# A change to a kernel

A Trainium2 kernel in raw Bass. Each change is traced through the code before it is run; then its result is given, and at the end why.

## The inputs

From the reference program:

~~~python
D_MODEL = 1024
BATCH = 1
SEQ = 256
DEPTH = 2
DEC_BATCH = 8
DEC_SEQ = 16
PAST_LEN = 512
CHUNK = 64
QBLK = 128
N_MIXERS = 2
N_MLA = (DEPTH + 1) // 2
N_RET = DEPTH // 2
MLA_HEADS = D_MODEL // 128
QK_NOPE = 128
QK_ROPE = 64
V_HEAD = 128
Q_LORA = 3 * D_MODEL // 8
KV_LORA = D_MODEL // 4
MLA_SCALE = (QK_NOPE + QK_ROPE) ** -0.5
RET_HEADS = 4
RET_DK = D_MODEL // RET_HEADS
RET_DV = 2 * D_MODEL // RET_HEADS
FFN_DIM = 256 * ((8 * D_MODEL // 3 + 255) // 256)
EPS = 1e-6
ROPE_THETA = 10000.0
kernel_name = 'mla_retention_macaron_stream_step'
_drawn_inputs = setup_inputs
def setup_inputs(seed: int = 0) -> dict:
    key = jax.random.key(seed)
    ks = iter(jax.random.split(key, 40))
    D, F = D_MODEL, FFN_DIM
    def nrm(shape, scale=1.0):
        return jax.random.normal(next(ks), shape, jnp.float32) * scale
    def gain(shape):
        return 1.0 + 0.01 * jax.random.normal(next(ks), shape, jnp.float32)
    return {
        'x_prompt': nrm((BATCH, SEQ, D)),
        'x_sample': nrm((DEC_BATCH, DEC_SEQ, D)),
        'cache_ckv': nrm((N_MLA, DEC_BATCH, PAST_LEN, KV_LORA)),
        'cache_kpe': nrm((N_MLA, DEC_BATCH, PAST_LEN, QK_ROPE)),
        'state_ret': nrm((N_RET, DEC_BATCH, RET_HEADS, RET_DK, RET_DV)),
        'norm_ffn1': gain((DEPTH, D)),
        'w_ffn1_gate': nrm((DEPTH, D, F), D ** -0.5),
        'w_ffn1_up': nrm((DEPTH, D, F), D ** -0.5),
        'w_ffn1_down': nrm((DEPTH, F, D), F ** -0.5),
        'norm_mix': gain((DEPTH, D)),
        'w_dq': nrm((N_MLA, D, Q_LORA), D ** -0.5),
        'q_norm': gain((N_MLA, Q_LORA)),
        'w_uq': nrm((N_MLA, Q_LORA, MLA_HEADS * (QK_NOPE + QK_ROPE)), Q_LORA ** -0.5),
        'w_dkv': nrm((N_MLA, D, KV_LORA + QK_ROPE), D ** -0.5),
        'kv_norm': gain((N_MLA, KV_LORA)),
        'w_uk': nrm((N_MLA, KV_LORA, MLA_HEADS, QK_NOPE), KV_LORA ** -0.5),
        'w_uv': nrm((N_MLA, KV_LORA, MLA_HEADS, V_HEAD), KV_LORA ** -0.5),
        'w_o_mla': nrm((N_MLA, MLA_HEADS * V_HEAD, D), (MLA_HEADS * V_HEAD) ** -0.5),
        'w_ret_in': nrm((N_RET, D, 2 * RET_HEADS * RET_DK + 2 * RET_HEADS * RET_DV), D ** -0.5),
        'ret_gn': gain((N_RET, RET_HEADS * RET_DV)),
        'w_ret_out': nrm((N_RET, RET_HEADS * RET_DV, D), (RET_HEADS * RET_DV) ** -0.5),
        'norm_ffn2': gain((DEPTH, D)),
        'w_ffn2_gate': nrm((DEPTH, D, F), D ** -0.5),
        'w_ffn2_up': nrm((DEPTH, D, F), D ** -0.5),
        'w_ffn2_down': nrm((DEPTH, F, D), F ** -0.5),
        'norm_final': gain((D,)),
    }
def setup_inputs(seed=0):
    import zlib
    import numpy as np
    out = dict(_drawn_inputs(seed))
    spreads = {}
    factors = {'norm_ffn1': 6.905,
     'norm_mix': 3.635,
     'q_norm': 8.0,
     'kv_norm': 5.83,
     'ret_gn': 64.0,
     'norm_ffn2': 21.911,
     'norm_final': 31.365}
    for name, (base, spread) in spreads.items():
        noise = np.random.default_rng([zlib.crc32(name.encode()), seed]).standard_normal(out[name].shape)
        drawn = base * np.exp(spread * noise) if base else spread * noise
        out[name] = jnp.asarray(drawn.astype(out[name].dtype))
    for name, factor in factors.items():
        out[name] = (out[name] * factor).astype(out[name].dtype)
    return out
~~~

## The kernel

This version passes the check below. Parts that the changes do not touch are left out, as marked.

~~~python
import math
from contextlib import ExitStack
import concourse.bass as bass
import numpy as np
from concourse import mybir
from concourse.alu_op_type import AluOpType as ALU
F32 = mybir.dt.float32
F32R = mybir.dt.float32r
ACT = mybir.ActivationFunctionType
AX = mybir.AxisListType
P = 128
D_MODEL, SEQ, DEPTH, DEC_BATCH, DEC_SEQ, PAST_LEN = 1024, 256, 2, 8, 16, 512
# ... lines 13 to 15 left out
RET_HEADS = 4
RET_DK, RET_DV = D_MODEL // RET_HEADS, 2 * D_MODEL // RET_HEADS
# ... lines 18 to 20 left out
T = SEQ + DEC_BATCH * DEC_SEQ
TT = T // P
# ... lines 23 to 38 left out
def stream_kernel(nc, a, out):
    ctx = ExitStack()
    with ctx:
        def sb(name, shape, dt=F32, where=ctx):
            return where.enter_context(nc.sbuf_tensor(name, shape, dt))
# ... lines 44 to 49 left out
        def sem(name):
            if name not in sems:
                sems[name] = ctx.enter_context(nc.semaphore(name))
            return sems[name]
# ... lines 54 to 57 left out
        WH = sb("WH", [P, 2, SLOT], F32R)
        WL = sb("WL", [P, 2, SLOT], F32R)
# ... lines 60 to 62 left out
        rsb = sb("rsb", [P, T + TT])
# ... lines 64 to 67 left out
        bank = [ctx.enter_context(nc.psum_tensor(f"bank{i}", [P, 512], F32)) for i in range(8)]
# ... lines 69 to 94 left out
        def split_hi(act, c, s, turn, width):
# ... lines 96 to 98 left out
            for dst, src in cuts(s, width):
                ins = act.activation(dst(WH), src, ACT.Copy)
            ins.then_inc(hi_done, 1)
        def split_lo(dve, c, s, width):
            dve.wait_ge(hi_done, c + 1)
            for dst, src in cuts(s, width):
                ins = dve.tensor_tensor(dst(WL), src, dst(WH).bitcast(F32), ALU.subtract)
# ... lines 106 to 118 left out
        def norm_sums_pool(pool, s, base=0):
            pool.wait_ge(sem(f"x_ready{s}"), base + 1)
            pool.tensor_tensor(acc[:, :], X[:, 0, :], X[:, 0, :], ALU.mult).then_inc(sem("acc"), 1)
            with pool.Fori(1, KD) as m:
                pool.wait_ge(sem(f"x_ready{s}"), m + (base + 1))
                pool.wait_ge(sem("acc"), m + KD * s)
                pool.tensor_tensor(sq[:, 0, :], tile(X, m), tile(X, m), ALU.mult).then_inc(sem("sq"), 1)
# ... lines 126 to 140 left out
        def norm_root_act(act, s, columns=slice(0, T + TT)):
            act.wait_ge(sem("var_done"), 2 * s + 2)
            act.activation(rsb[:, columns], var[:, columns], ACT.Sqrt).then_inc(sem("rs"), 1)
        XH_SPLIT = KD // 2
        def start_sp(sp, ffn):
# ... lines 146 to 148 left out
            for half in range(2):
                cols = slice(half * D_MODEL // 2, (half + 1) * D_MODEL // 2)
                for t, src in enumerate(x_tiles):
                    sp.dma_start(xtok[:, t, cols], src[:, cols]).then_inc(sem(f"xtok_in{half}"), 16)
                row = 0
                for name, li in GAINS if half == 0 else []:
                    src = a[name][li] if li is not None else a[name]
                    src = src.rearrange("(k p) -> k p", p=P)
                    sp.dma_start(grow[row:row + src.shape[0], :], src).then_inc(sem("gain_in"), 16)
                    row += src.shape[0]
            ffn.load_gate(sp, 0, 1)
        def start_pe(pe):
# ... lines 161 to 163 left out
            for k in range(KD):
                if k % XH_SPLIT == 0:
                    pe.wait_ge(sem(f"xtok_in{k // XH_SPLIT}"), 16 * TT)
# ... lines 167 to 201 left out
        class Ffn:
# ... lines 203 to 216 left out
            def load_gate(self, sp, i, j):
                cols = bass.ds((2 * i + j) * P, P)
                load(sp, self.c0 + j + 2 * i, (self.c0 + j) % 2, [((0, KD * P), self.wg[:, :, cols]),
                                                                  ((KD * P, 2 * KD * P), self.wu[:, :, cols])])
            def sp(self, sp):
                first = 1 if self.c0 == 0 else 0
# ... lines 223 to 225 left out
                with sp.Fori(0, KD) as m:
                    for j in (0, 1):
                        c = self.c1 + j + 2 * m
                        k0, k1 = j * HALF, j * HALF + HALF // 2
                        cols = bass.ds(m * P, P)
# ... lines 231 to 233 left out
            def pe(self, pe):
                def gate_pair(i, first):
                    for j in (0, 1):
                        s = (self.c0 + j) % 2
                        pe.wait_ge(lo_done, self.c0 + j + 2 * i + 1)
                        for part, ps in ((0, gate_ps[j]), (1, up_ps[j])):
                            if not first:
                                pe.wait_ge(self.act_done if part else self.scaled, 2 * i + (self.n0 + j - 1))
                            def w(W, k):
                                at = (part * KD + k) * P
# ... lines 244 to 275 left out
            def act(self, act):
                def gate_pair(i, widths):
                    for j in (0, 1):
# ... lines 279 to 283 left out
                        act.activation(tile(AH, n), au[:, j, :], ACT.Copy).then_inc(self.ah_done, 1)
# ... lines 285 to 309 left out
            def dve(self, dve):
                def gate_pair(i, widths):
                    for j in (0, 1):
# ... lines 313 to 316 left out
                        dve.tensor_tensor(gs[:, j, :], gate_ps[j][:, 0:T], rsb[:, 0:T], ALU.mult).then_inc(self.scaled, 1)
                        dve.wait_ge(self.silu_done, n + (self.n0 + 1))
                        dve.wait_ge(multiplied, c + 1)
                        dve.tensor_tensor(au[:, j, :], up_ps[j][:, 0:T], si[:, j, :], ALU.mult).then_inc(self.act_done, 1)
                        split_lo(dve, c + 2, (self.c0 + j) % 2, widths[j])
                        dve.wait_ge(self.ah_done, n + (self.n0 + 1))
                        dve.tensor_tensor(tile(AL, n), au[:, j, :], tile(AH, n).bitcast(F32), ALU.subtract).then_inc(self.al_done, 1)
# ... lines 324 to 333 left out
                def down_pair(i, widths):
                    for q in (0, 1):
# ... lines 336 to 341 left out
                        last = isinstance(m, int) and m == KD - 1
# ... lines 343 to 357 left out
        def gain_y(act, m):
            act.wait_ge(sem(f"x_ready{N_NORMS - 1}"), m + 1)
            act.activation(gs[:, m % 2, :], X[:, m, :], ACT.Copy, scale=gain(FINAL_GAIN + m)).then_inc(sem("y_gained"), 1)
# ... lines 361 to 367 left out
        def take_y(act, m):
            act.wait_ge(sem("y_turned"), m + 1)
            act.activation(ytok[:, :, m * P:(m + 1) * P],
                           gate_ps[m % 2][:, 0:T].rearrange("p (t n) -> p t n", n=P), ACT.Copy).then_inc(sem("y_taken"), 1)
# ... lines 372 to 374 left out
        def end_act(act):
# ... lines 376 to 378 left out
            act.activation(ytok[:, 1, :], ytok[:, 1, :], ACT.Copy, scale=rsb[:, T + 1:T + 2]).then_inc(sem("y_done1"), 1)
        def end_dve(dve):
# ... lines 381 to 383 left out
            for t in (0, 2):
                dve.tensor_scalar(ytok[:, t, :], ytok[:, t, :], rsb[:, T + t:T + t + 1], None, ALU.mult).then_inc(sem("y_done0"), 1)
        def end_sp(sp):
            for t in range(TT):
# ... lines 388 to 390 left out
                sp.dma_start(dst, ytok[:, t, :]).then_inc(sem("stored"), 16)
# ... lines 392 to 438 left out
        class Mla:
# ... lines 440 to 450 left out
            def sp(self, sp):
# ... lines 452 to 455 left out
                first, second = (0, KD * P), (KD * P, 2 * KD * P)
# ... lines 457 to 471 left out
            def sp_attention(self, sp):
                sp.wait_ge(multiplied, self.c0 + 7)
                sp.wait_ge(sem("m_rope"), 3 + 3 * 4)
                for b in range(DEC_BATCH):
                    if b == NCB:
                        for t in range(TT):
                            sp.wait_ge(sem("m_tok"), t + 1)
                            for o, n, lo, hi in (("ckv", KV_LORA, 0, KV_LORA), ("kpe", ROPE, KV_LORA, LR)):
# ... lines 480 to 483 left out
                                sp.dma_start(dst, tok[:, t, lo:hi]).then_inc(sem("stored"), 16)
# ... lines 485 to 565 left out
            def pe_prompt(self, pe):
# ... lines 567 to 603 left out
                def scores(h):
# ... lines 605 to 611 left out
                    at = 0
# ... lines 613 to 620 left out
                def turn(h):
                    pe.wait_ge(sem("m_pr"), 2 * (h + 1))
                    if h < 2:
                        pe.wait_ge(sem("m_tok"), TT)
# ... lines 625 to 629 left out
                def mix(h):
# ... lines 631 to 636 left out
                    at = 0
# ... lines 638 to 667 left out
            def pe_sample(self, pe):
# ... lines 669 to 707 left out
                def mix(b):
# ... lines 709 to 711 left out
                    for t in range(KV):
                        for k in range(NC + 1):
                            lhs = cc[:, b % NCB, k, t * P:(t + 1) * P] if k < NC else tok[:, TT - 1, t * P:(t + 1) * P]
# ... lines 715 to 727 left out
                for i, ps in enumerate(down_ps):
# ... lines 729 to 734 left out
            def act(self, act):
                for q in range(3):
# ... lines 737 to 740 left out
                    for t in ((0, 1), (2,), ())[q]:
                        act.wait_ge(sem("m_proj"), t + 1)
                        act.activation(cqh[:, t, :], cq[:, t, :], ACT.Copy, scale=gain(Q_GAIN + t)).then_inc(sem("m_cqh"), 1)
# ... lines 744 to 748 left out
                for i, ps in enumerate((gate_ps[0], gate_ps[1], up_ps[0], up_ps[1])):
                    act.wait_ge(sem("m_wukT"), i + 1)
                    act.activation(wukT[:, 2 * i:2 * i + 2, :].rearrange("p h n -> p (h n)"), ps[:, :], ACT.Copy).then_inc(sem("m_wukT_out"), 1)
                act.wait_ge(sem("m_rope"), 3 + 3 * 4)
                for i, ps in enumerate((down_ps[0], down_ps[1], norm_ps, misc_ps)):
                    act.wait_ge(sem("m_val"), i + 1)
                    act.activation(val[:, i // 2, (i % 2) * 512:(i % 2 + 1) * 512], ps[:, :], ACT.Copy).then_inc(sem("m_val_out"), 1)
                for t in range(TT):
                    act.wait_ge(sem("m_tok_turned"), t + 1)
                    act.activation(tok[:, t, :], down_ps[t % 2][:, 0:LR], ACT.Copy).then_inc(sem("m_tok"), 1)
                def sample_queries(i):
                    act.wait_ge(sem("m_qlat"), i + 1)
                    ps = (gate_ps[0], gate_ps[1], up_ps[0], up_ps[1])[i]
                    for t in range(KV):
                        act.activation(lat[:, t, :, 2 * i:2 * i + 2, :].rearrange("p b e q -> p e b q"),
                                       ps[:, t * 2 * P:(t + 1) * 2 * P].rearrange("p (e b q) -> p e b q", e=2, b=DEC_BATCH),
                                       ACT.Copy).then_inc(sem("m_lat"), 1)
                for i in range(MLA_HEADS + 3):
# ... lines 767 to 769 left out
                    if i < MLA_HEADS:
# ... lines 771 to 773 left out
                        act.activation(kn[:, i % 2, :], gate_ps[i % 2][:, 0:SEQ], ACT.Copy).then_inc(sem("m_kn"), 1)
                    h = i - 3
                    if h >= 0:
                        act.wait_ge(sem("m_mixed"), h + 1)
                        act.activation(XH[:, h, 0:SEQ], (norm_ps, misc_ps)[h % 2][:, 0:SEQ], ACT.Copy).then_inc(sem("m_oh"), 1)
                    h = i - 2
                    if 0 <= h < MLA_HEADS:
# ... lines 781 to 783 left out
                        act.activation(prT[:, h % 2, :], down_ps[h % 2][:, 0:SC], ACT.Copy).then_inc(sem("m_prT"), 1)
                    h = i - 1
                    if 0 <= h < MLA_HEADS:
# ... lines 787 to 789 left out
                        at = 0
                        for blk in range(NP):
                            n = (blk + 1) * QBLK
                            act.activation(pr[:, h % 2, at:at + n], up_ps[h % 2][:, at:at + n], ACT.Exp,
                                           bias=stat[:, h % 2, 2 + blk:3 + blk], scale=MLA_SCALE,
                                           accum_out=stat[:, h % 2, 4 + blk:5 + blk]).then_inc(sem("m_exp"), 1)
                            at += n
                for i in range(DEC_BATCH + 2):
                    b = i - 2
                    if 0 <= b < DEC_BATCH:
# ... lines 800 to 802 left out
                        act.activation(psT[:, b % 2, PAST], down_ps[1][:, :], ACT.Copy).then_inc(sem("m_psT"), 1)
                        act.activation(psT[:, b % 2, NEW], norm_ps[:, 0:P], ACT.Copy).then_inc(sem("m_psT"), 1)
                    b = i - 1
                    if 0 <= b < DEC_BATCH:
                        act.wait_ge(sem("m_snegmax"), b + 1)
                        act.wait_ge(sem("m_zero"), b + 1)
                        act.activation(ps_[:, b % 2, PAST], up_ps[1][:, :], ACT.Exp, bias=stat[:, b % 2, 2:3], scale=MLA_SCALE,
                                       accum_out=stat[:, b % 2, 4:5]).then_inc(sem("m_sexp"), 1)
                        at = PAST_LEN + b * DEC_SEQ
                        act.activation(ps_[:, b % 2, at:at + DEC_SEQ], down_ps[0][:, 0:DEC_SEQ], ACT.Exp,
                                       bias=stat[:, b % 2, 2:3], scale=MLA_SCALE,
                                       accum_out=stat[:, b % 2, 5:6]).then_inc(sem("m_sexp"), 1)
                    b = i
                    if b < DEC_BATCH:
                        for t in range(KV):
# ... lines 818 to 820 left out
                            act.activation(kt[:, b % 2, t, :], gate_ps[t][:, :], ACT.Copy).then_inc(sem("m_kt_act"), 1)
                for i in range(2):
                    act.wait_ge(sem("m_vout"), i + 1)
                    act.activation(XH[:, 4 * i:4 * i + 4, SEQ:T], down_ps[i][:, :].rearrange("p (h n) -> p h n", h=4),
                                   ACT.Copy).then_inc(sem("m_oh"), 1)
                for q in range(7, 6 + KD // 2):
                    self.look_act(act, q)
                act.wait_ge(sem("stored"), 16 * 2 * TT)
# ... lines 829 to 833 left out
            def dve(self, dve):
# ... lines 835 to 837 left out
                def root(ss, name, n):
                    dve.wait_ge(sem(ss), 1)
                    dve.tensor_scalar(var[:, 0:T], norm_ps[:, 0:T], 1.0 / n, EPS, ALU.mult, ALU.add).then_inc(sem(name), 1)
                    dve.wait_ge(sem(name), 1)
                    dve.reciprocal(var[:, 0:T], var[:, 0:T]).then_inc(sem(name), 1)
                for q in range(3):
                    for part in range(2):
# ... lines 845 to 848 left out
                        dve.tensor_tensor(targets[t], (gate_ps, up_ps)[part][q % 2][:, 0:T], rsb[:, 0:T], ALU.mult)\
                           .then_inc(sem("m_proj"), 1)
                    self.look_dve(dve, q)
                    for t in ((0, 1), (2,), ())[q]:
                        dve.wait_ge(sem("m_cqh"), t + 1)
                        dve.scalar_tensor_tensor(cql[:, t, :], cq[:, t, :], gain(Q_GAIN + t), cqh[:, t, :].bitcast(F32),
                                                 ALU.mult, ALU.subtract).then_inc(sem("m_cql"), 1)
                def turned_by_sin(n):
# ... lines 857 to 861 left out
                    dve.tensor_tensor(pe_sin[:, :], misc_ps[:, 0:T], msin, ALU.mult).then_inc(sem("m_turn_read"), 1)
                turned_by_sin(0)
                dve.wait_ge(sem("m_rq"), 1)
                for g in range(4):
                    q = 3 + g
                    for part in range(3):
# ... lines 868 to 871 left out
                        dve.tensor_tensor(dst, (gate_ps, up_ps, down_ps)[part][q % 2][:, 0:T], rq[:, :], ALU.mult)\
# ... lines 873 to 878 left out
                    if g == 1:
                        dve.wait_ge(sem("m_rkv"), 1)
                        for t in range(KV):
                            dve.scalar_tensor_tensor(ckvT[:, t, :], ckv[:, t, :], gain(KV_GAIN + t), rkv[:, :],
                                                     ALU.mult, ALU.mult).then_inc(sem("m_ckvT"), 1)
                self.look_dve(dve, 6)
                for i in range(MLA_HEADS + 3):
                    h = i - 3
                    if h >= 0:
                        dve.wait_ge(sem("m_oh"), h + 1)
                        dve.tensor_tensor(XL[:, h, 0:SEQ], (norm_ps, misc_ps)[h % 2][:, 0:SEQ], XH[:, h, 0:SEQ].bitcast(F32),
                                          ALU.subtract).then_inc(sem("m_ol"), 1)
                    h = i - 1
                    if 0 <= h < MLA_HEADS:
                        dve.wait_ge(sem("m_scores"), h + 1)
                        at = 0
                        for blk in range(NP):
                            n = (blk + 1) * QBLK
                            dve.tensor_reduce(stat[:, h % 2, blk:blk + 1], up_ps[h % 2][:, at:at + n], AX.X, ALU.max)\
                               .then_inc(sem("m_max"), 1)
                            at += n
                        dve.wait_ge(sem("m_max"), 2 * (h + 1))
                        dve.tensor_scalar(stat[:, h % 2, 2:4], stat[:, h % 2, 0:2], -MLA_SCALE, None, ALU.mult)\
# ... lines 902 to 905 left out
                        at = 0
                        for blk in range(NP):
                            n = (blk + 1) * QBLK
                            dve.tensor_scalar(pr[:, h % 2, at:at + n], pr[:, h % 2, at:at + n], stat[:, h % 2, 6 + blk:7 + blk],
                                              None, ALU.mult).then_inc(sem("m_pr"), 1)
                            at += n
                for i in range(DEC_BATCH + 2):
                    b = i - 1
                    if 0 <= b < DEC_BATCH:
# ... lines 915 to 921 left out
                        dve.tensor_scalar(st[:, 2:3], st[:, 3:4], -MLA_SCALE, None, ALU.mult).then_inc(sem("m_snegmax"), 1)
# ... lines 923 to 927 left out
                        dve.tensor_scalar(ps_[:, b % 2, :], ps_[:, b % 2, :], st[:, 7:8], None, ALU.mult).then_inc(sem("m_ps"), 1)
# ... lines 929 to 940 left out
                for i in range(2):
                    dve.wait_ge(sem("m_oh"), MLA_HEADS + i + 1)
                    dve.tensor_tensor(XL[:, 4 * i:4 * i + 4, SEQ:T], down_ps[i][:, :].rearrange("p (h n) -> p h n", h=4),
                                      XH[:, 4 * i:4 * i + 4, SEQ:T].bitcast(F32), ALU.subtract).then_inc(sem("m_ol"), 1)
# ... lines 945 to 952 left out
                dve.wait_ge(sem("stored"), 16 * 2 * TT)
# ... lines 954 to 957 left out
            def pool(self, pool):
# ... lines 959 to 963 left out
                for name, src, n, total, ready in (("q", cq, KQ, acc_q, 0), ("kv", ckv, KV, acc_kv, KQ)):
                    for t in range(n):
# ... lines 966 to 969 left out
                        pool.tensor_tensor(dst, src[:, t, :], src[:, t, :], ALU.mult)\
# ... lines 971 to 974 left out
                for n in range(5):
# ... lines 976 to 981 left out
                    pool.tensor_tensor(pe_cos[:, :], pe_raw[:, :], mcos, ALU.mult).then_inc(sem("m_rope"), 1)
# ... lines 983 to 998 left out
        HV, E, D = RET_DV, RET_DV // P, RET_DK // P
        PAIR = 2 * DEC_SEQ
        PAIRS = DEC_BATCH // 2
        N_NEW = D * (DEC_BATCH + 1)
        HC = 4 * P + P + 8
# ... lines 1004 to 1020 stand in the diff
            nsp = sb("nsp", [P, D, HV], F32, r)
            on = sb("on", [P, TT, HV], F32, r)
            rst = sb("rst", [P, 3, 4], F32, r)
            zf = sb("zf", [P, 2, T], F32, r)
            zh = sb("zh", [P, E, T], F32R, r)
            zl = sb("zl", [P, E, T], F32R, r)
        class Retention:
            PER = 8
            STORES = (16 * PAIRS, 16 * (PAIRS + 1))
            def __init__(self, s, c0):
                self.s, self.c0 = s, c0
                self.stored = (sem("r_stored0"), sem("r_stored1"))
# ... lines 1033 to 1035 left out
            V_BANKS = ((bank[0], bank[4], bank[5]), (bank[6], bank[1], bank[7]))
            TURNED_K, SCORES = (bank[2], bank[2], bank[3]), bank[4]
            O_BANKS = (bank[5], bank[6], bank[7])
            G_BANKS = (bank[0], bank[1], bank[0], bank[1])
            NEW_BANKS = (bank[2:6] * 3) + [bank[2], bank[3], bank[4], bank[6], bank[7], bank[1]]
# ... lines 1041 to 1047 left out
            def sp(self, sp):
                win = a["w_ret_in"][0].rearrange("(k p) n -> p k n", p=P)
                wout = a["w_ret_out"][0].rearrange("(k p) n -> p k n", p=P)
                first, second = (0, KD * P), (KD * P, 2 * KD * P)
                k0, v0 = RET_HEADS * RET_DK, 2 * RET_HEADS * RET_DK
                g0 = v0 + RET_HEADS * HV
                def chunk(h, q, pieces):
                    load(sp, self.c0 + q + self.PER * h, (self.c0 + q) % 2, pieces)
                def tiles(col):
                    return [(first, win[:, :, bass.ds(col, P)]), (second, win[:, :, bass.ds(col + P, P)])]
                with sp.Fori(0, RET_HEADS) as h:
                    chunk(h, 0, tiles(h * RET_DK))
                    chunk(h, 1, tiles(h * RET_DK + k0))
                    for j in range(2):
                        w = win[:, :, bass.ds(h * HV + (v0 + j * 2 * P), 2 * P)]
                        chunk(h, 2 + j, [(first, w[:, 0:KD // 2, :]), (second, w[:, KD // 2:KD, :])])
                    for j in range(2):
                        chunk(h, 4 + j, tiles(h * HV + (g0 + j * 2 * P)))
                    for j in range(2):
                        w = wout[:, :, j * 4 * P:(j + 1) * 4 * P]
                        chunk(h, 6 + j, [(first, w[:, bass.ds(h * E, E // 2), :]), (second, w[:, bass.ds(h * E + E // 2, E // 2), :])])
            @property
            def x_done(self):
                return sem(f"x_ready{self.s + 1}")
# ... lines 1072 to 1077 stand in the diff
                    self.pe_head(pe, h)
            def pe_head(self, pe, h):
                c = self.c0 + self.PER * h
                def slot(q):
                    return (self.c0 + q) % 2
                def columns(q, banks, free=None):
# ... lines 1084 to 1086 left out
                    for part, ps in enumerate(banks):
# ... lines 1088 to 1093 left out
                def values(q, banks, free=None):
# ... lines 1095 to 1097 left out
                    for t, ps in enumerate(banks):
# ... lines 1099 to 1104 left out
                        mm.then_inc(multiplied if t == TT - 1 else sem("r_part"), 1)
# ... lines 1106 to 1108 left out
                values(2, self.V_BANKS[0])
                values(3, self.V_BANKS[1], (sem("r_rot"), 8 * h + 4))
                pe.wait_ge(sem("r_T"), 4 * h + 4)
                for t, ps in enumerate(self.TURNED_K):
                    for d in range(D):
# ... lines 1114 to 1120 stand in the diff
                    for d in range(D):
# ... lines 1122 to 1128 stand in the diff
                    for d in range(D):
                        for j in range(PAIRS):
# ... lines 1131 to 1141 stand in the diff
                        pe.wait_ge(sem("r_ns"), N_NEW * h + PAIRS * part)
# ... lines 1143 to 1155 stand in the diff
                    if part == 0:
                        pe.wait_ge(lo_done, c + (q + 1))
                    if n >= 2:
                        pe.wait_ge(sem("r_gt"), E * h + (n - 1))
                    for k in range(KD):
# ... lines 1161 to 1163 left out
                def turn(e):
                    for t in range(TT):
# ... lines 1166 to 1170 left out
                pe.wait_ge(sem("r_on"), TT * h + TT)
# ... lines 1172 to 1176 left out
                pe.wait_ge(sem("r_ns"), N_NEW * h + 3 * PAIRS)
                turn(3)
                new_states(3)
                for d in range(D):
                    if d == 0:
                        pe.wait_ge(sem("r_z"), E * h + 2)
# ... lines 1183 to 1190 stand in the diff
                    if m % 4 == 0:
                        pe.wait_ge(lo_done, c + (q + 1))
                    if m == 0:
                        pe.wait_ge(sem("r_z"), E * h + 3)
                    if m == 2:
# ... lines 1196 to 1204 left out
            def act(self, act):
# ... lines 1206 to 1210 left out
                for i in range(2):
                    act.wait_ge(self.stored[i], self.STORES[i] * RET_HEADS + 16)
                norm_root_act(act, self.s + 1)
            def act_head(self, act, h):
                c = self.c0 + self.PER * h
                for q in (-1, 0, 1):
                    self.look_act(act, h, q)
                def value_tiles(j):
                    for t, ps in enumerate(self.V_BANKS[j]):
                        if t < TT - 1:
# ... lines 1221 to 1227 stand in the diff
                    act.activation(sg[:, e, :], gt[:, e % 2, :], ACT.Silu).then_inc(sem("r_sg"), 1)
                def z_hi(e):
                    act.wait_ge(sem("r_z"), E * h + (e + 1))
                    act.activation(zh[:, e, :], zf[:, e % 2, :], ACT.Copy).then_inc(sem("r_zh"), 1)
                value_tiles(0)
                self.look_act(act, h, 2)
# ... lines 1234 to 1242 stand in the diff
                    act.activation(on[:, t, :], self.O_BANKS[t][:, :], ACT.Square, accum_out=rst[:, 0, t:t + 1]).then_inc(sem("r_sq"), 1)
                act.wait_ge(sem("r_var"), 2 * h + 2)
                act.activation(rst[:, 2, 0:TT], rst[:, 1, 0:TT], ACT.Sqrt).then_inc(sem("r_root"), 1)
                act.wait_ge(sem("r_root"), h + 1)
                for t in range(TT):
                    act.activation(on[:, t, :], self.O_BANKS[t][:, :], ACT.Copy, scale=rst[:, 2, t:t + 1]).then_inc(sem("r_on"), 1)
# ... lines 1249 to 1255 left out
                z_hi(2)
                z_hi(3)
                for q in (5, 6):
                    self.look_act(act, h, q)
            def dve(self, dve):
# ... lines 1261 to 1267 stand in the diff
                with dve.Fori(0, RET_HEADS) as h:
                    self.dve_head(dve, h)
                for m in range(KD):
                    norm_tile_dve(dve, self.s + 1, m, gain(KD * (self.s + 1) + m))
                self.look_dve(dve, RET_HEADS, -1)
                for i in range(2):
                    dve.wait_ge(self.stored[i], self.STORES[i] * RET_HEADS + 16)
                norm_root_dve(dve, self.s + 1)
            def dve_head(self, dve, h):
                c = self.c0 + self.PER * h
                cos, sin = rturn[:, 0, :], rturn[:, 1, :]
                self.look_dve(dve, h, -1)
                for i in range(2):
                    dve.wait_ge(sem("r_part"), 8 * h + (i + 1))
                    if i:
                        dve.wait_ge(sem("r_T"), 4 * h + 2)
                    x1, x2 = (self.Q_BANKS, self.K_BANKS)[i]
                    dve.tensor_tensor(rot4[:, 0, :], x1[:, 0:T], cos, ALU.mult).then_inc(sem("r_rot"), 1)
                    dve.tensor_tensor(rot4[:, 1, :], x1[:, 0:T], sin, ALU.mult).then_inc(sem("r_rot"), 1)
                    dve.wait_ge(multiplied, c + (i + 1))
# ... lines 1288 to 1297 stand in the diff
                dve.wait_ge(sem("r_var"), 2 * h + 1)
                dve.reciprocal(rst[:, 1, 0:TT], rst[:, 1, 0:TT]).then_inc(sem("r_var"), 1)
                def gate(e):
                    if e % 2:
                        dve.wait_ge(multiplied, c + (4 + e // 2 + 1))
# ... lines 1303 to 1306 left out
                    dve.tensor_tensor(gt[:, e % 2, :], self.G_BANKS[e][:, 0:T], rsb[:, 0:T], ALU.mult).then_inc(sem("r_gt"), 1)
                def new_states(part):
                    odd, d = part // D, part % D
                    dve.wait_ge(sem("r_new"), (4 + D) * h + (part + 1))
                    for j in range(PAIRS):
                        n = PAIRS * part + j
                        old = st[:, 2 * j + odd, d, :]
                        dve.scalar_tensor_tensor(old, old, hc[:, G16:G16 + 1], self.NEW_BANKS[n][:, :],
                                                 ALU.mult, ALU.add).then_inc(sem("r_ns"), 1)
                def z(e):
# ... lines 1317 to 1320 left out
                    dve.scalar_tensor_tensor(zf[:, e % 2, :], self.TURNED_O[e][:, 0:T], gains[:, bass.ds(E * h + (RET_GAIN + e), 1)],
                                             sg[:, e, :], ALU.mult, ALU.mult).then_inc(sem("r_z"), 1)
# ... lines 1323 to 1338 left out
                dve.wait_ge(self.stored[1], self.STORES[1] * h + 16)
                for d in range(D):
                    n = 4 * PAIRS + d
                    dve.wait_ge(sem("r_new"), (4 + D) * h + (4 + d + 1))
                    dve.tensor_copy(nsp[:, d, :], self.NEW_BANKS[n][:, :]).then_inc(sem("r_ns"), 1)
                self.look_dve(dve, h, 5)
                for m, ps in enumerate(self.OUT_BANKS):
# ... lines 1346 to 1350 left out
                    if m == 3:
                        self.look_dve(dve, h, 6)
            def dve_zl(self, dve, h, e):
                dve.wait_ge(sem("r_zh"), E * h + (e + 1))
                dve.tensor_tensor(zl[:, e, :], zf[:, e % 2, :], zh[:, e, :].bitcast(F32), ALU.subtract).then_inc(sem("r_zl"), 1)
# ... lines 1356 to 1362 stand in the diff
                    return x.rearrange("h (d p) e -> p (h d) e", p=P)[:, bass.ds(h * D, D), :]
                def wait_at_mark(i, count, value):
                    pool.wait_ge(count, value)
                    pool.tensor_tensor(mark[:, i:i + 1], ones[:, 0:1], ones[:, 0:1], ALU.mult).then_inc(sem("r_mark"), 1)
                with pool.Fori(0, RET_HEADS) as h:
                    pool.dma_start(hc[:, :], a["c_ret"][:, bass.ds(h * HC, HC)]).then_inc(sem("r_hc_in"), 16)
                    for odd in range(2):
                        wait_at_mark(odd, self.stored[odd], self.STORES[odd] * h + 16)
                        for b in range(odd, DEC_BATCH, 2):
                            pool.dma_start(st[:, b, :, :], head_of(a["state_ret"][0, b], h)).then_inc(self.st_in[odd], 16)
                    for i, dst in enumerate((qT, kT)):
                        pool.wait_ge(sem("r_rot"), 8 * h + (4 * i + 4))
                        pool.tensor_tensor(dst[:, 0, :], rot4[:, 0, :], rot4[:, 2, :], ALU.subtract).then_inc(sem("r_T"), 1)
                        pool.tensor_tensor(dst[:, 1, :], rot4[:, 1, :], rot4[:, 3, :], ALU.add).then_inc(sem("r_T"), 1)
                        if i == 0:
                            pool.wait_ge(sem("r_hc_in"), 16 * h + 16)
                            pool.wait_ge(sem("r_T"), 4 * h + 2)
                            for d in range(D):
                                def runs(x, n):
                                    return x.rearrange("p (j e n) -> p j e n", e=n, n=DEC_SEQ)
                                pool.tensor_tensor(runs(qz[:, d, :], 4)[:, :, 0:4:3, :], runs(qT[:, d, SEQ:T], 2),
                                                   runs(hc[:, XI], 2), ALU.mult).then_inc(sem("r_qz"), 1)
                    for odd in range(2):
                        wait_at_mark(2 + odd, sem("r_ns"), N_NEW * h + 2 * PAIRS * (odd + 1))
                        for b in range(odd, DEC_BATCH, 2):
                            pool.dma_start(head_of(out["new_state_sample"][0, b], h), st[:, b, :, :])\
                                .then_inc(self.stored[odd], 16)
                    wait_at_mark(4, sem("r_ns"), N_NEW * h + N_NEW)
                    pool.dma_start(head_of(out["new_state_prompt"][0, 0], h), nsp[:, :, :]).then_inc(self.stored[1], 16)
# ... lines 1392 to 1398 left out
        block = ctx.enter_context(nc.Block())
        @block.sync
        def _(sp):
# ... lines 1402 to 1408 left out
            sp.wait_ge(sem("stored"), 16 * STORES)
        @block.gpsimd
# ... lines 1411 to 1414 left out
        @block.scalar
# ... lines 1416 to 1420 left out
        @block.vector
# ... lines 1422 to 1426 left out
        @block.tensor
# ... lines 1428 to 1432 left out
def constants():
# ... lines 1434 to 1447 left out
    scale = RET_DK ** -0.5
# ... lines 1449 to 1451 left out
    for g in lg:
        prompt = np.where(i >= p, np.exp(g * np.maximum(i - p, 0)), 0.0) * scale
        mine = (p // DEC_SEQ == j // DEC_SEQ) & (j % DEC_SEQ >= s)
        sample = np.where(mine, np.exp(g * np.maximum(j % DEC_SEQ - s, 0)), 0.0) * scale
        xi = np.broadcast_to(np.exp(g * (j % DEC_SEQ + 1)), (P, P))
        z = np.exp(g * (DEC_SEQ - 1 - s)) * scale
        even = p // DEC_SEQ % 2 == 0
        zeta = [np.exp(g * (SEQ - 1 - p)) * scale, np.exp(g * (SEQ - 1 - P - p)) * scale, z * even, z * ~even,
                np.full((P, 1), np.exp(g * DEC_SEQ)), np.zeros((P, 3))]
        heads.append(np.concatenate([prompt, prompt[:, 0:P], sample, xi] + zeta, axis=1))
    return {"c_ident": np.eye(P, dtype=f), "c_mla": mla, "c_rtab": np.concatenate(angles(RET_DK), axis=1),
# ... lines 1463 to 1466 left out
OUTPUTS = [("y_prompt", (1, SEQ, D_MODEL)), ("y_sample", (DEC_BATCH, DEC_SEQ, D_MODEL)),
           ("new_ckv_prompt", (1, 1, SEQ, KV_LORA)), ("new_kpe_prompt", (1, 1, SEQ, ROPE)),
           ("new_state_prompt", (1, 1, RET_HEADS, RET_DK, RET_DV)),
           ("new_ckv_sample", (1, DEC_BATCH, DEC_SEQ, KV_LORA)), ("new_kpe_sample", (1, DEC_BATCH, DEC_SEQ, ROPE)),
           ("new_state_sample", (1, DEC_BATCH, RET_HEADS, RET_DK, RET_DV))]
# ... lines 1472 to 1483 left out
~~~

## The check

Each version is built for the chip and then run in the instruction-level simulator with its race detector on. The run must end, and the outputs must be finite and agree with the reference within bounds. A version can fail by a data race, a semaphore race, a deadlock, NaN or inf, wrong values, a read of memory that it has not written, or a refusal by the build. The simulator fills memory that was never written with NaN and refuses most reads of bytes that still belong to an earlier tile. The race detector takes semaphore waits and drains, with what follows from them, as order. Queue order serves between TensorE's matmuls and transposes, except in the row-tile case below; on another engine it does not order a compute instruction's write after an earlier compute instruction's read, whatever the distance. It also counts as data races, when nothing orders them, two engines on one PSUM bank and 32-partition quadrant, reads included; two matmuls from different row tiles of one tiling mode into one bank and quadrant; and two Pool instructions in which different Q7 cores both read or both write the same 16 partitions, the cores being counted from each operand's start partition. A wait on an engine's compute instruction covers its earlier compute instructions. Most reads of SBUF or PSUM bytes last written under another tensor's name are refused, padding included.

## Change 1, to the kernel above

~~~diff
--- before.py
+++ after.py
@@ -1004,17 +1004,20 @@
         DECAY, XI, ZETA = slice(0, 4 * P), slice(4 * P, 5 * P), 5 * P
         G16 = ZETA + 4
         with ExitStack() as r:
-            rtab = sb("rtab", [P, 2, T], F32, r)
             rturn = sb("rturn", [P, 2, T], F32, r)
             hc = sb("hc", [P, HC], F32, r)
             rot4 = sb("rot4", [P, 4, T], F32, r)
             qT = sb("qT", [P, D, T], F32, r)
             kT = sb("kT", [P, D, T], F32, r)
-            kz = sb("kz", [P, 4, RET_DK], F32, r)
-            vt = sb("vt", [P, TT, HV], F32, r)
+            kh = sb("kh", [P, 4, RET_DK], F32R, r)
+            kl = sb("kl", [P, 4, RET_DK], F32R, r)
+            vh = sb("vh", [P, TT, HV], F32R, r)
+            vl = sb("vl", [P, TT, HV], F32R, r)
             gt = sb("gt", [P, 2, T], F32, r)
             sg = sb("sg", [P, E, T], F32, r)
-            at_ = sb("at_", [P, 4 * P], F32, r)
+            at_ = gt[:, :, :].rearrange("p e n -> p (e n)")[:, 0:4 * P]
+            ah = sb("ah", [P, 4 * P], F32R, r)
+            al = sb("al", [P, 4 * P], F32R, r)
             qz = sb("qz", [P, D, DEC_BATCH * PAIR], F32, r)
             st = sb("st", [P, DEC_BATCH, D, HV], F32, r)
             mark = sb("mark", [P, 5], F32, r)
@@ -1072,6 +1075,9 @@
             def sp_end(self, sp):
                 for i in range(2):
                     sp.wait_ge(self.stored[i], self.STORES[i] * RET_HEADS + 16)
+            def turned_keys(self):
+                t0, t1, ts = (ps[:, at:at + RET_DK] for ps, at in zip(self.TURNED_K, (0, RET_DK, 0)))
+                return t0, t1, ts, ts
             def pe(self, pe):
                 norm_sum_pe(pe, self.s)
                 with pe.Fori(0, RET_HEADS) as h:
@@ -1114,7 +1120,7 @@
                         at = (t % 2 * D + d) * P
                         mm = pe.transpose(ps[:, at:at + P], kT[:, d, t * P:(t + 1) * P], ident[:, :])
                 mm.then_inc(sem("r_k_turned"), 1)
-                pe.wait_ge(sem("r_v"), 6 * h + 2)
+                pe.wait_ge(sem("r_vl"), 6 * h + 2)
                 for at, ks, qs in ((0, slice(0, P), slice(0, SEQ)), (2 * P, slice(P, SEQ), slice(P, SEQ)),
                                    (3 * P, slice(SEQ, T), slice(SEQ, T))):
                     n = qs.stop - qs.start
@@ -1122,7 +1128,7 @@
                         mm = pe.matmul(self.SCORES[:, at:at + n], kT[:, d, ks], qT[:, d, qs], start=(d == 0), stop=(d == D - 1))
                 mm.then_inc(sem("r_scores"), 1)
                 o0, o1, os = self.O_BANKS
-                pe.wait_ge(sem("r_v"), 6 * h + 6)
+                pe.wait_ge(sem("r_vl"), 6 * h + 6)
                 pe.wait_ge(sem("r_qz"), D * h + D)
                 for odd in range(2):
                     pe.wait_ge(self.st_in[odd], 16 * PAIRS * h + 16 * PAIRS)
@@ -1131,11 +1137,16 @@
                             b = 2 * j + odd
                             pe.matmul(os[j * PAIR:(j + 1) * PAIR, :], qz[:, d, b * PAIR:(b + 1) * PAIR], st[:, b, d, :],
                                       start=(odd == 0 and d == 0), stop=False)
-                pe.wait_ge(sem("r_at"), h + 1)
-                pe.matmul(os[:, :], at_[:, 3 * P:4 * P], vt[:, 2, :], start=False, stop=True)
-                pe.matmul(o0[:, :], at_[:, 0:P], vt[:, 0, :], start=True, stop=True)
-                pe.matmul(o1[:, :], at_[:, P:2 * P], vt[:, 0, :], start=True, stop=False)
-                pe.matmul(o1[:, :], at_[:, 2 * P:3 * P], vt[:, 1, :], start=False, stop=True).then_inc(sem("r_o"), 1)
+                pe.wait_ge(sem("r_al"), h + 1)
+                def weighted(o, block, t, first, last):
+                    a = slice(block * P, (block + 1) * P)
+                    pe.matmul(o[:, :], ah[:, a], vh[:, t, :], start=first, stop=False)
+                    pe.matmul(o[:, :], ah[:, a], vl[:, t, :], start=False, stop=False)
+                    return pe.matmul(o[:, :], al[:, a], vh[:, t, :], start=False, stop=last)
+                weighted(os, 3, 2, False, True)
+                weighted(o0, 0, 0, True, True)
+                weighted(o1, 1, 0, True, False)
+                weighted(o1, 2, 1, False, True).then_inc(sem("r_o"), 1)
                 def new_states(part):
                     odd, d = part // D, part % D
                     if part:
@@ -1143,13 +1154,13 @@
                     if part == 3:
                         pe.wait_ge(sem("r_z"), E * h + 1)
                     if part == 0:
-                        pe.wait_ge(sem("r_kz"), 4 * h + 4)
+                        pe.wait_ge(sem("r_kl"), 4 * h + 4)
                         pe.wait_ge(sem("r_on"), TT * h + 1)
-                    for j in range(PAIRS):
-                        n = PAIRS * part + j
-                        rows = slice(j * PAIR, (j + 1) * PAIR)
-                        mm = pe.matmul(self.NEW_BANKS[n][:, :], kz[rows, 2 + odd, d * P:(d + 1) * P], vt[rows, 2, :],
-                                       start=True, stop=True)
+                    for turn_, (k, v) in enumerate(((kh, vh), (kh, vl), (kl, vh))):
+                        for j in range(PAIRS):
+                            rows = slice(j * PAIR, (j + 1) * PAIR)
+                            mm = pe.matmul(self.NEW_BANKS[PAIRS * part + j][:, :], k[rows, 2 + odd, d * P:(d + 1) * P],
+                                           v[rows, 2, :], start=(turn_ == 0), stop=(turn_ == 2))
                     mm.then_inc(sem("r_new"), 1)
                 def gate(n):
                     q, part = 4 + n // 2, n % 2
@@ -1183,8 +1194,9 @@
                     else:
                         pe.wait_ge(sem("r_gt"), E * h + E)
                     for t in range(2):
-                        mm = pe.matmul(self.NEW_BANKS[4 * PAIRS + d][:, :], kz[:, t, d * P:(d + 1) * P], vt[:, t, :],
-                                       start=(t == 0), stop=(t == 1))
+                        for k, v in ((kh, vh), (kh, vl), (kl, vh)):
+                            mm = pe.matmul(self.NEW_BANKS[4 * PAIRS + d][:, :], k[:, t, d * P:(d + 1) * P], v[:, t, :],
+                                           start=(t == 0 and k is kh and v is vh), stop=(t == 1 and k is kl))
                     mm.then_inc(sem("r_new"), 1)
                 for m, ps in enumerate(self.OUT_BANKS):
                     q = 6 + m // 4
@@ -1221,7 +1233,7 @@
                             act.wait_ge(sem("r_part"), 8 * h + (2 + 2 * j + t + 1))
                         else:
                             act.wait_ge(multiplied, c + (2 + j + 1))
-                        act.activation(vt[:, t, j * 2 * P:(j + 1) * 2 * P], ps[:, 0:2 * P], ACT.Copy,
+                        act.activation(vh[:, t, j * 2 * P:(j + 1) * 2 * P], ps[:, 0:2 * P], ACT.Copy,
                                        scale=rsb[:, T + t:T + t + 1]).then_inc(sem("r_v"), 1)
                 def silu(e):
                     act.wait_ge(sem("r_gt"), E * h + (e + 1))
@@ -1234,9 +1246,10 @@
                 value_tiles(1)
                 act.wait_ge(sem("r_hc_in"), 16 * h + 16)
                 act.wait_ge(sem("r_k_turned"), h + 1)
-                t0, t1, ts = (ps[:, at:at + RET_DK] for ps, at in zip(self.TURNED_K, (0, RET_DK, 0)))
-                for i, src in enumerate((t0, t1, ts, ts)):
-                    act.activation(kz[:, i, :], src, ACT.Copy, scale=hc[:, ZETA + i:ZETA + i + 1]).then_inc(sem("r_kz"), 1)
+                for i, src in enumerate(self.turned_keys()):
+                    act.activation(kh[:, i, :], src, ACT.Copy, scale=hc[:, ZETA + i:ZETA + i + 1]).then_inc(sem("r_kh"), 1)
+                act.wait_ge(sem("r_at"), h + 1)
+                act.activation(ah[:, :], at_, ACT.Copy).then_inc(sem("r_ah"), 1)
                 self.look_act(act, h, 3)
                 act.wait_ge(sem("r_o"), h + 1)
                 for t in range(TT):
@@ -1261,7 +1274,7 @@
                 dve.wait_ge(sem("rs"), self.s + 1)
                 for i in range(2):
                     dve.wait_ge(self.stored[i], 16)
-                    ins = dve.tensor_tensor(rturn[:, i, :], rtab[:, i, :], rsb[:, 0:T], ALU.mult)
+                    ins = dve.tensor_tensor(rturn[:, i, :], rturn[:, i, :], rsb[:, 0:T], ALU.mult)
                     ins.then_inc(sem("r_rturn"), 1)
                 dve.wait_ge(sem("r_rturn"), 2)
                 dve.tensor_copy(rst[:, 2, 3:4], ones[:, 0:1]).then_inc(self.x_done, 1)
@@ -1288,10 +1301,24 @@
                     dve.tensor_tensor(rot4[:, 2, :], x2[:, 0:T], sin, ALU.mult).then_inc(sem("r_rot"), 1)
                     dve.tensor_tensor(rot4[:, 3, :], x2[:, 0:T], cos, ALU.mult).then_inc(sem("r_rot"), 1)
                     self.look_dve(dve, h, i)
+                def value_rests(j):
+                    for t, ps in enumerate(self.V_BANKS[j]):
+                        dve.wait_ge(sem("r_v"), 6 * h + (3 * j + t + 1))
+                        cols = slice(j * 2 * P, (j + 1) * 2 * P)
+                        dve.scalar_tensor_tensor(vl[:, t, cols], ps[:, 0:2 * P], rsb[:, T + t:T + t + 1],
+                                                 vh[:, t, cols].bitcast(F32), ALU.mult, ALU.subtract).then_inc(sem("r_vl"), 1)
+                value_rests(0)
                 self.look_dve(dve, h, 2)
+                value_rests(1)
                 dve.wait_ge(sem("r_hc_in"), 16 * h + 16)
                 dve.wait_ge(sem("r_scores"), h + 1)
-                dve.tensor_tensor(at_[:, :], self.SCORES[:, :], hc[:, DECAY], ALU.mult).then_inc(sem("r_at"), 1)
+                dve.tensor_tensor(at_, self.SCORES[:, :], hc[:, DECAY], ALU.mult).then_inc(sem("r_at"), 1)
+                for i, src in enumerate(self.turned_keys()):
+                    dve.wait_ge(sem("r_kh"), 4 * h + (i + 1))
+                    dve.scalar_tensor_tensor(kl[:, i, :], src, hc[:, ZETA + i:ZETA + i + 1], kh[:, i, :].bitcast(F32),
+                                             ALU.mult, ALU.subtract).then_inc(sem("r_kl"), 1)
+                dve.wait_ge(sem("r_ah"), h + 1)
+                dve.tensor_tensor(al[:, :], at_, ah[:, :].bitcast(F32), ALU.subtract).then_inc(sem("r_al"), 1)
                 self.look_dve(dve, h, 3)
                 dve.wait_ge(sem("r_sq"), TT * h + TT)
                 dve.tensor_scalar(rst[:, 1, 0:TT], rst[:, 0, 0:TT], 1.0 / HV, EPS, ALU.mult, ALU.add).then_inc(sem("r_var"), 1)
@@ -1356,7 +1383,7 @@
             def pool(self, pool):
                 pool.wait_ge(multiplied, self.c0)
                 for i in range(2):
-                    pool.dma_start(rtab[:, i, :], a["c_rtab"][:, i * T:(i + 1) * T]).then_inc(self.stored[i], 16)
+                    pool.dma_start(rturn[:, i, :], a["c_rtab"][:, i * T:(i + 1) * T]).then_inc(self.stored[i], 16)
                 pool.memset(qz[:, :, :], 0.0).then_inc(sem("r_zero"), 1)
                 pool.wait_ge(sem("r_zero"), 1)
                 def head_of(x, h):
~~~

### Trace

1. The hunks, in order.
- Allocation: `rtab`, `kz`, `vt` go; F32R `kh`, `kl`, `vh`, `vl`, `ah`, `al` come; `at_` becomes a view of `gt`.
- `turned_keys`: slices of bank 2, bank 2, bank 3, bank 3.
- PE: two `r_v` waits become `r_vl` waits.
- PE: `weighted` issues three matmuls per block behind `r_al`.
- PE `new_states`: waits on `r_kl`; three turns over four row slices.
- PE prompt states: six matmuls per `d`.
- ACT: writes `vh`, `kh`, and `ah` from `at_`.
- DVE: `rturn` is scaled in place; `value_rests` writes `vl`; `kl` and `al` are written.
- Pool: `c_rtab` is loaded into `rturn`.

2. Space. With T = 384, TT = 3, HV = 512, per partition: removed are `rtab` 3072, `kz` 4096, `vt` 6144, `at_` 2048, in all 15360 bytes. Added are 8192 + 12288 + 4096 = 24576. Growth is 9216 bytes. The other allocations are left out, so the total cannot be formed.

3. New names and their writers. The scoped `ExitStack` reuses bytes of earlier phases, so each new tensor must be written before it is read. `vh` and `vl`: j = 0, 1 times 256 columns, t = 0..2, the whole [3, 512]. `kh` and `kl`: i = 0..3, whole. `ah` and `al`: whole. `at_` is elements 0..511 of the 768 in a `gt` row, written whole by DVE and read under the name `gt`. `rturn` is loaded by Pool behind `pool.wait_ge(multiplied, self.c0)`, and DVE reads half i after `dve.wait_ge(self.stored[i], 16)`; the increment stays 16, so `STORES[i] * h + 16` holds. The in-place multiply runs once, outside `Fori`, with identical input and output patterns.

4. Operands. Each new DVE instruction has at most one PSUM tensor input, a pointer scalar in SBUF, and SBUF inputs from partition 0. The outputs are SBUF, 4 bytes wide. In `weighted` and the state matmuls both operands are F32R; the moving width is 512, one bank. Row slices start at 0, 32, 64, 96 for both operands. Whether a float32r matmul takes a 32-row tile: the Trainium skill does not say. It gives the forced `col_grp` of float32r, and these outputs span all 128 partitions.

5. Value banks. j = 0 uses banks 0, 4, 5; j = 1 uses 6, 1, 7. Can ACT and DVE sit in one bank? DVE reads tile t after `r_v` reaches `6 * h + (3 * j + t + 1)`, that is 1..6 at h = 0 and 19..24 at h = 3, each the ACT read of that bank. ACT has then moved to another bank. Can PE overwrite before DVE reads? Scores write bank 4 (j = 0, t = 1) after `r_vl` ≥ 6h + 2, the increment of that read. Banks 5, 6, 7 are written after `r_vl` ≥ 6h + 6, which covers all six reads and so also precedes the gates into banks 0 and 1. Closed by those two waits.

6. Deadlock around `value_rests`. At h = 0 DVE needs `r_v` = 6 before `look_dve(h, 3)`. ACT's `value_tiles(1)` needs `values(3)`, issued on PE before the transposes and before any `r_vl` wait. ACT passes `look_act(h, 2)` first; DVE's `look_dve(h, 2)` precedes `value_rests(1)`. The look helpers are left out; from the printed `split_lo`, DVE waits on `hi_done`. DVE reaches `look_dve(h, 2)` needing only `r_v` ≥ 3, given by `value_tiles(0)` ahead of `look_act(h, 2)`. The printed waits form a chain.

7. The chain to `r_al`. PE gives `r_k_turned`, then `r_scores`. DVE writes `at_` (`r_at` = h + 1). ACT needs only `r_k_turned` and `r_hc_in` for `kh`, then waits `r_at`, gives `r_ah`. DVE waits `r_kh`, then `r_ah`, gives `r_al`, on which PE waits. All of this precedes `look(h, 3)` on both engines, and none of it needs that look. No cycle.

8. Turned keys. Do ACT and DVE collide in banks 2 and 3? ACT reads i = 0, 1 from bank 2 and i = 2, 3 from bank 3. DVE's wait for i = 0 is only `r_kh` ≥ 4h + 1, and its read `t0` is bank 2, columns 0..255, all 128 partitions. ACT's i = 1 reads bank 2, columns 256..511. The Trainium skill, PSUM — Partial Sum Buffer, states that a ScalarE read and a VectorE read in one bank and quadrant collide even at disjoint columns, and the check counts them as a race.

9. Does an earlier wait order DVE's i = 0 after ACT's i = 1? DVE's waits before it: `r_v` ≥ 6h + 6, ACT's value copies, which precede the `kh` copies; `r_hc_in`, a DMA; `r_scores`, from PE, whose own waits were `r_vl` ≥ 6h + 2 and `r_T`, with nothing from `kh`. `look_dve(h, 2)` pairs with `look_act(h, 2)`, also before `kh`. So DVE knows only ACT's i = 0. In reverse, ACT's i = 1 follows i = 0 with no wait on DVE; its next wait, `r_at`, stands after all four copies and signals an instruction before the `kl` loop. The pair is unordered at h = 0. The same holds in bank 3: DVE's i = 2 waits for `r_kh` ≥ 3 and reads `ts` while ACT's i = 3 reads `ts`. DVE's i = 1 and i = 3 are ordered by values 2 and 4.

10. The alias `at_` in `gt`. DVE's `gate(0)` writes `gt[:, 0, :]` later in the head. It follows PE's gate matmuls, which follow `r_al` ≥ h + 1; that covers DVE's `al` read and, through `r_ah`, ACT's read. In the next head the write of `at_` follows `r_v` ≥ 6(h + 1) + 6, an ACT instruction after the previous head's `silu` reads of `gt`. Closed by `r_v`.

11. Reuse across heads. ACT's `vh`, `kh`, `ah` writes follow waits on later PE instructions (`r_part`, `r_k_turned`, and `r_scores` through `r_at`), which cover the previous head's matmuls and, through `r_vl`, `r_kl`, `r_al`, DVE's reads. PE rewrites banks 2 and 3 in `new_states(0)` after `r_kl` ≥ 4h + 4, which covers both readers.

12. Accumulation and row tiles. In `new_states` row tile j keeps its own bank over three turns (part 0: banks 2, 3, 4, 5), with `start` on turn 0 only. The prompt group starts once at t = 0, (`kh`, `vh`), and stops at t = 1, `kl`. `o0` and `o1` start on their first matmul; `os` continues its group. The three products omit only the low-times-low term.

13. Weighing. The missing order in steps 8 and 9 follows from printed waits and exists on every schedule, first in bank 2 at h = 0. Space and the float32r row tile are unformed or unstated and rank below it. The forecast is a data race: ACT and DVE in one PSUM bank, DVE's `kl` read of i = 0 against ACT's `kh` read of i = 1.

Verdict before the run: it fails with a data race (chance of passing: 6 in 100).

### Result

The version failed with a data race.

~~~text
PsumBankConflict: PSUM bank conflict (core 0): DVE READ(bank2) and the earlier Activation READ(bank2) both use PSUM bank 2, partitions 0-31, and nothing orders them: the earlier instruction is Activation instruction #441 and engine DVE is only synchronized with Activation instructions through #440.
Prior Instruction I-1690 : ACT Activation out=[dt.float32r@kh_set+256:[[1024, 128], [1, 256]]] in=[dt.float32@bank2_set+256:[[512, 128], [1, 256]], 0, dt.float32@hc_set+641:[[648, 128], [1, 1]], 0] func=ActivationFunctionType.Copy  update:S[r_kh]++1
Current Instruction I-2996 : DVE TensorScalarPtr wait:S[r_kh]>=R[DVE_tmp_2993] out=[dt.float32r@kl_set:[[1024, 128], [1, 256]]] in=[dt.float32@bank2_set:[[512, 128], [1, 256]], dt.float32@hc_set+640:[[648, 128], [1, 1]], dt.float32@kh_set:[[1024, 128], [1, 256]]] op0=AluOpType.mult reverse0=False op1=AluOpType.subtract reverse1=False apply_transpose=False is_tensor_scalar_addr=False is_scalar_tensor_tensor=True is_tensor_tensor_scan=False negate_second_output=False  update:S[r_kl]++1
~~~

## Trying a fix

Steps 8 and 9 found this race. ACT instruction #441 is the i = 1 copy, at `kh_set+256` and `hc_set+641`; DVE's i = 0 subtraction knows ACT only through #440. All four `kh` copies must precede DVE's first bank read, which also orders bank 3.

~~~diff
--- before.py
+++ after.py
@@ -1315,5 +1315,5 @@
                 dve.tensor_tensor(at_, self.SCORES[:, :], hc[:, DECAY], ALU.mult).then_inc(sem("r_at"), 1)
                 for i, src in enumerate(self.turned_keys()):
-                    dve.wait_ge(sem("r_kh"), 4 * h + (i + 1))
+                    dve.wait_ge(sem("r_kh"), 4 * h + 4)
                     dve.scalar_tensor_tensor(kl[:, i, :], src, hc[:, ZETA + i:ZETA + i + 1], kh[:, i, :].bitcast(F32),
                                              ALU.mult, ALU.subtract).then_inc(sem("r_kl"), 1)
~~~

Count 4 * h + 4 covers ACT's last read of banks 2 and 3 before DVE's first. ACT needs only `r_k_turned` and `r_hc_in` for those copies, and DVE has already issued the `r_at` instruction, so no cycle arises. No increment or allocation changes. The value banks keep their per-bank order. A fault later in the head, such as the `gt` alias behind left-out gate waits or the float32r row tiles, remains the smaller risk. Chance of passing: 85 in 100.

The patched version passed the check.

The pass confirms that the `kl` reads are now ordered after the `kh` copies; the patched version was not run on a chip. It cures the fault with more order than needed: "All four `kh` copies must precede DVE's first bank read" is false, since bank 2 needs two of them, a count of 4 * h + 2. DVE's bank 2 reads can no longer overlap ACT's bank 3 copies. The bank 3 pair was never tested alone.

## Why change 1 failed

The rule is in the check's statement and in the Trainium skill, PSUM — Partial Sum Buffer: two engines in one bank and quadrant collide, reads included, even at disjoint columns. Before the change only ACT read the turned keys, so no such pair existed. The kernel would go wrong on a chip when the two reads overlap: that page gives a collision error and mostly wrong data for colliding readers (not run).

The trace in hindsight. Steps 8 and 9 decided it and named the reported pair. They also named the bank 3 pair, which no run reported and which the patched version orders too. One slip in step 9: PE's "own waits were `r_vl` ≥ 6h + 2 and `r_T`, with nothing from `kh`". At h ≥ 1, PE has also waited `r_kl` ≥ 4(h − 1) + 4, which follows the previous head's `kh` copies. The list also omits `r_rot` ≥ 8h + 4, a count of DVE's own earlier instructions, which is passed to `values(3)`. Neither orders this head's `kh` copies, so the finding stands. Step 4 gives each new DVE instruction a pointer scalar; the `tensor_tensor` that writes `al` has none, which changes nothing. Step 6 rested on left-out look helpers; step 10 partly on a left-out wait in DVE's `gate`, and step 11 on `r_part` counts whose increments are partly left out. The patched version keeps the allocations and matmuls, which settles space (step 2) and the 32-row float32r tile (step 4) for the build and simulator only.

To carry over. When a change adds a second engine as reader of PSUM data that another engine copies out in slices, map each slice to its bank. Each access of the new reader must be ordered, one way or the other, with every access of the other engine to that bank and quadrant, not only with the copy of the slice it consumes. Either the new reader waits for the other engine's last access there, or the other engine's later accesses wait for the new reader.
